# A change to a kernel

A Trainium2 kernel in Tile. Each change is traced through the code before it is run; then its result is given, and at the end why.

## The reference

~~~python
import math
import jax, jax.numpy as jnp
from jax import lax
import numpy as np
D_MODEL = 1024
BATCH = 1
SEQ = 1024
DEPTH = 1
PLE_DIM = 256
MIX_WIDTH = D_MODEL
ATTN_WIDTH = MIX_WIDTH // 2
SGU_WIDTH = MIX_WIDTH - ATTN_WIDTH
HEAD_DIM = 64
N_ATTN_HEADS = ATTN_WIDTH // HEAD_DIM
N_SGU_GROUPS = 4
SGU_GROUP_DIM = SGU_WIDTH // N_SGU_GROUPS
SGU_CHUNK = 128
DILATION_PAIRS = ((128, 1), (512, 4), (2048, 16))
QBLK = 128
D_FF = ((8 * D_MODEL + 3 * 256 - 1) // (3 * 256)) * 256
PROJ_COLS = 3 * ATTN_WIDTH + 2 * SGU_WIDTH
EPS = 1e-6
NEG = -1e30
kernel_name = "hybrid_dilated_attn_gmlp_block"
def rmsnorm(x, g):
    xf = x.astype(jnp.float32)
    y = xf * lax.rsqrt(jnp.mean(xf * xf, axis=-1, keepdims=True) + EPS)
    return (y * g.astype(jnp.float32)).astype(x.dtype)
def layernorm(x, g, b):
    xf = x.astype(jnp.float32)
    mu = jnp.mean(xf, axis=-1, keepdims=True)
    xc = xf - mu
    y = xc * lax.rsqrt(jnp.mean(xc * xc, axis=-1, keepdims=True) + EPS)
    return (y * g.astype(jnp.float32) + b.astype(jnp.float32)).astype(x.dtype)
def dilated_branch(q, k, v, slopes, window, dilation):
    B, H, S, hd = q.shape
    span = dilation * QBLK
    s_pad = -(-S // span) * span
    M = s_pad // dilation
    nb = M // QBLK
    n_steps = window // dilation
    pad = ((0, 0), (0, 0), (0, s_pad - S), (0, 0))
    def to_blocks(t):
        t = jnp.pad(t, pad).reshape(B, H, M, dilation, hd).transpose(0, 1, 3, 2, 4)
        return t.reshape(B, H, dilation, nb, QBLK, hd)
    def with_prev(t):
        prev = jnp.pad(t, ((0, 0), (0, 0), (0, 0), (1, 0), (0, 0), (0, 0)))[:, :, :, :-1]
        return jnp.concatenate([prev, t], axis=-2)
    qb = to_blocks(q)
    kc = with_prev(to_blocks(k))
    vc = with_prev(to_blocks(v))
    s = jnp.einsum('bhrnqc,bhrnkc->bhrnqk', qb, kc)
    qi = jnp.arange(QBLK)[:, None]
    ki = jnp.arange(2 * QBLK)[None, :]
    steps = QBLK + qi - ki
    blk = jnp.arange(nb)[:, None, None]
    valid = (steps >= 0) & (steps <= n_steps) & (blk * QBLK - QBLK + ki >= 0)
    dist = (jnp.clip(steps, 0, None) * dilation).astype(jnp.float32)
    bias = -slopes[:, None, None] * dist[None]
    s = s + bias[None, :, None, None]
    s = jnp.where(valid[None, None, None], s, NEG)
    mx = jnp.max(s, axis=-1, keepdims=True)
    e = jnp.exp(s - mx)
    den = jnp.sum(e, axis=-1)
    o = jnp.einsum('bhrnqk,bhrnkc->bhrnqc', e, vc) / den[..., None]
    lse = mx[..., 0] + jnp.log(den)
    o = o.reshape(B, H, dilation, M, hd).transpose(0, 1, 3, 2, 4).reshape(B, H, s_pad, hd)[:, :, :S]
    lse = lse.reshape(B, H, dilation, M).transpose(0, 1, 3, 2).reshape(B, H, s_pad)[:, :, :S]
    return o, lse
def dilated_attention(q, k, v):
    B, S, _ = q.shape
    dtype = q.dtype
    def heads(t):
        return t.reshape(B, S, N_ATTN_HEADS, HEAD_DIM).transpose(0, 2, 1, 3).astype(jnp.float32)
    qh = heads(q) * (HEAD_DIM ** -0.5)
    kh, vh = heads(k), heads(v)
    slopes = 2.0 ** (-8.0 * (jnp.arange(N_ATTN_HEADS, dtype=jnp.float32) + 1.0) / N_ATTN_HEADS)
    outs, lses = [], []
    for window, dilation in DILATION_PAIRS:
        o, l = dilated_branch(qh, kh, vh, slopes, window, dilation)
        outs.append(o)
        lses.append(l)
    w = jax.nn.softmax(jnp.stack(lses, axis=0), axis=0)
    out = jnp.sum(w[..., None] * jnp.stack(outs, axis=0), axis=0)
    return out.transpose(0, 2, 1, 3).reshape(B, S, ATTN_WIDTH).astype(dtype)
def spatial_gating(u, z, ln_g, ln_b, w_s, b_s):
    B, S, _ = u.shape
    nc = S // SGU_CHUNK
    u = jax.nn.gelu(u).reshape(B, S, N_SGU_GROUPS, SGU_GROUP_DIM)
    z = jax.nn.gelu(z).reshape(B, S, N_SGU_GROUPS, SGU_GROUP_DIM)
    z = layernorm(z, ln_g, ln_b)
    zc = z.reshape(B, nc, SGU_CHUNK, N_SGU_GROUPS, SGU_GROUP_DIM)
    causal = jnp.tril(jnp.ones((SGU_CHUNK, SGU_CHUNK), dtype=w_s.dtype))
    wm = w_s * causal[None]
    mixed = jnp.einsum('gij,bnjgc->bnigc', wm, zc) + b_s.T[None, None, :, :, None]
    out = u * mixed.reshape(B, S, N_SGU_GROUPS, SGU_GROUP_DIM)
    return out.reshape(B, S, SGU_WIDTH)
def setup_inputs(seed: int = 0) -> dict:
    key = jax.random.key(seed)
    ks = jax.random.split(key, 20)
    f32 = jnp.float32
    def nrm(k, shape, scale):
        return jax.random.normal(k, shape, f32) * scale
    def gain(k, shape):
        return 1.0 + 0.05 * jax.random.normal(k, shape, f32)
    L = DEPTH
    return {
        "x": jax.random.normal(ks[0], (BATCH, SEQ, D_MODEL), f32),
        "p": jax.random.normal(ks[1], (DEPTH, BATCH, SEQ, PLE_DIM), f32),
        "ln_pre_mix": gain(ks[2], (L, D_MODEL)),
        "w_in": nrm(ks[3], (L, D_MODEL, PROJ_COLS), D_MODEL ** -0.5),
        "sgu_ln_g": gain(ks[4], (L, SGU_GROUP_DIM)),
        "sgu_ln_b": nrm(ks[5], (L, SGU_GROUP_DIM), 0.02),
        "w_spatial": nrm(ks[6], (L, N_SGU_GROUPS, SGU_CHUNK, SGU_CHUNK), SGU_CHUNK ** -0.5),
        "b_spatial": gain(ks[7], (L, N_SGU_GROUPS, SGU_CHUNK)),
        "attn_out_norm": gain(ks[8], (L, ATTN_WIDTH)),
        "sgu_out_norm": gain(ks[9], (L, SGU_WIDTH)),
        "w_out": nrm(ks[10], (L, MIX_WIDTH, D_MODEL), MIX_WIDTH ** -0.5),
        "ln_post_mix": gain(ks[11], (L, D_MODEL)),
        "ln_pre_ffn": gain(ks[12], (L, D_MODEL)),
        "w_gate_up": nrm(ks[13], (L, D_MODEL, 2 * D_FF), D_MODEL ** -0.5),
        "w_down": nrm(ks[14], (L, D_FF, D_MODEL), D_FF ** -0.5),
        "ln_post_ffn": gain(ks[15], (L, D_MODEL)),
        "w_pe_gate": nrm(ks[16], (L, D_MODEL, D_MODEL), D_MODEL ** -0.5),
        "b_pe_gate": nrm(ks[17], (L, D_MODEL), 0.02),
        "w_pe_proj": nrm(ks[18], (L, PLE_DIM, D_MODEL), PLE_DIM ** -0.5),
    }
def reference(x, p, ln_pre_mix, w_in, sgu_ln_g, sgu_ln_b, w_spatial, b_spatial,
              attn_out_norm, sgu_out_norm, w_out, ln_post_mix, ln_pre_ffn, w_gate_up,
              w_down, ln_post_ffn, w_pe_gate, b_pe_gate, w_pe_proj):
    h = x
    splits = [ATTN_WIDTH, 2 * ATTN_WIDTH, 3 * ATTN_WIDTH, 3 * ATTN_WIDTH + SGU_WIDTH]
    for i in range(DEPTH):
        a = rmsnorm(h, ln_pre_mix[i])
        proj = a @ w_in[i]
        q, k, v, u, z = jnp.split(proj, splits, axis=-1)
        attn = dilated_attention(q, k, v)
        sgu = spatial_gating(u, z, sgu_ln_g[i], sgu_ln_b[i], w_spatial[i], b_spatial[i])
        groups = jnp.concatenate([rmsnorm(attn, attn_out_norm[i]),
                                  rmsnorm(sgu, sgu_out_norm[i])], axis=-1)
        mixed = groups @ w_out[i]
        h = h + rmsnorm(mixed, ln_post_mix[i])
        f = rmsnorm(h, ln_pre_ffn[i])
        g, up = jnp.split(f @ w_gate_up[i], 2, axis=-1)
        y = (jax.nn.silu(g) * up) @ w_down[i]
        h = h + rmsnorm(y, ln_post_ffn[i])
        gate = jax.nn.sigmoid(h @ w_pe_gate[i] + b_pe_gate[i])
        h = h + gate * (p[i] @ w_pe_proj[i])
    return h
_drawn_inputs = setup_inputs
def setup_inputs(seed=0):
    import zlib
    import numpy as np
    out = dict(_drawn_inputs(seed))
    spreads = {}
    factors = {'sgu_ln_g': 15.116, 'sgu_ln_b': 30.38, 'b_pe_gate': 29.152, 'b_spatial': 4.555}
    for name, (base, spread) in spreads.items():
        noise = np.random.default_rng([zlib.crc32(name.encode()), seed]).standard_normal(out[name].shape)
        drawn = base * np.exp(spread * noise) if base else spread * noise
        out[name] = __import__('jax').numpy.asarray(drawn.astype(out[name].dtype))
    for name, factor in factors.items():
        out[name] = (out[name] * factor).astype(out[name].dtype)
    return out
~~~

## The kernel

This version passes the check below.

~~~python
import heapq
from contextlib import ExitStack
import numpy as np
import concourse.bass as bass
import concourse.tile as tile
from concourse import mybir
from concourse._compat import with_exitstack
F32 = mybir.dt.float32
F32R = mybir.dt.float32r
AF = mybir.ActivationFunctionType
ALU = mybir.AluOpType
PSUM = bass.MemoryType.PSUM
P = 128
S = 1024
D = 1024
NT = S // P
KT = D // P
H = 8
HD = 64
AW = 512
FF = 2816
PLE = 256
EPS = 1e-6
NEG = -1e30
DILATIONS = ((128, 1), (512, 4), (2048, 16))
class Weave:
    def __init__(self):
        self.now, self.seq, self.heap = 0.0, 0, []
    def add(self, us):
        self.now += us
    def go(self, gen, after=0.0):
        self.seq += 1
        heapq.heappush(self.heap, (self.now + after, self.seq, gen))
    def pump(self):
        while self.heap and self.heap[0][0] <= self.now:
            _, _, gen = heapq.heappop(self.heap)
            wait = next(gen, None)
            if wait is not None:
                self.go(gen, wait)
    def tick(self, us):
        self.now += us
        self.pump()
    def need(self, ready):
        while not ready():
            self.now = max(self.now, self.heap[0][0])
            self.pump()
@with_exitstack
def hybrid_block(ctx: ExitStack, tc, a, out):
    nc = tc.nc
    mid = ctx.enter_context(tc.tile_pool(name="mid", bufs=50))
    sml = ctx.enter_context(tc.tile_pool(name="sml", bufs=9))
    cst = ctx.enter_context(tc.tile_pool(name="cst", bufs=1))
    tiny = ctx.enter_context(tc.tile_pool(name="tiny", bufs=16))
    psp = ctx.enter_context(tc.tile_pool(name="psp", bufs=8, space=PSUM))
    uid = [0]
    def nm(s):
        uid[0] += 1
        return f"{s}_{uid[0]}"
    def M(dt=F32, shape=(P, 1024)):
        return mid.tile(list(shape), dt, tag="m", name=nm("m"))
    def SM(dt=F32, shape=(P, 512)):
        return sml.tile(list(shape), dt, tag="s", name=nm("s"))
    def PB(shape=(P, 512)):
        return psp.tile(list(shape), F32, tag="p", name=nm("p"))
    def T1(n=1):
        return tiny.tile([P, 8], F32, tag="t", name=nm("t"))[:, :n]
    W = Weave()
    def f32(ap):
        return ap.bitcast(F32)
    def split_lo(lo, x, hi):
        nc.vector.tensor_tensor(out=lo, in0=x, in1=f32(hi), op=ALU.subtract)
    def rows(w, k0, nk, c0, ncol):
        return w[k0 * P : (k0 + nk) * P, c0 : c0 + ncol].rearrange("(k p) n -> p k n", p=P)
    w_in, w_out, w_gu, w_dn = (a[n][0] for n in ("w_in", "w_out", "w_gate_up", "w_down"))
    w_pg, w_pp = a["w_pe_gate"][0], a["w_pe_proj"][0]
    def piece_a(w, c0, kk):
        return (512, [rows(w, 4 * kk + 2 * i, 2, c0, 512) for i in range(2)])
    def piece_2(w, c0, c1):
        return (256, [[rows(w, 4 * i, 4, c, P) for c in (c0, c1)] for i in range(2)])
    def piece_r(w, k0):
        return (1024, [rows(w, k0 + i, 1, 0, 1024) for i in range(2)])
    def load_raw(piece):
        n, parts = piece
        raws = []
        for part in parts:
            raw = M()
            rv = raw.rearrange("p (k n) -> p k n", n=n)
            if isinstance(part, list):
                for i, src in enumerate(part):
                    nc.sync.dma_start(rv[:, :, i * P : (i + 1) * P], src)
            else:
                nc.sync.dma_start(rv, part)
            raws.append(raw)
        return raws
    yd = tc.dram_tile([FF, S], F32, name="yd")
    NG = FF // P // 2
    pieces = []
    for c0 in (1024, 2048, 1536):
        pieces += [piece_a(w_in, c0, kk) for kk in range(2)]
    pieces += [piece_2(w_in, p * P, AW + p * P) for p in range(4)]
    pieces += [piece_a(w_out, nh * 512, kk) for kk in (1, 0) for nh in range(2)]
    for g in range(NG):
        pieces += [piece_r(yd, 2 * g), piece_r(w_dn, 2 * g)]
    pieces.append(piece_r(w_pp, 0))
    pieces += [piece_a(w_pg, nh * 512, kk) for nh in range(2) for kk in range(2)]
    class Stream:
        def __init__(self):
            self.loaded, self.taken, self.ready = 0, 0, {}
        def load(self, delay=8.0):
            i = self.loaded
            self.loaded += 1
            W.go(self.split(i, load_raw(pieces[i]), pieces[i][0]), delay)
        def split(self, i, raws, n):
            got = []
            for raw in raws:
                hi, lo = M(F32R), M(F32R)
                for c in range(2):
                    cs = slice(512 * c, 512 * (c + 1))
                    nc.scalar.copy(hi[:, cs], raw[:, cs])
                    split_lo(lo[:, cs], raw[:, cs], hi[:, cs])
                    if c == 0 or raw is not raws[-1]:
                        yield 1.0
                got += [(hi[:, c : c + n], lo[:, c : c + n]) for c in range(0, 1024, n)]
            self.ready[i] = got
        def ahead(self, n, delay=8.0):
            while self.loaded < min(len(pieces), self.taken + n):
                self.load(delay)
        def take(self, n=1, look=1):
            self.ahead(n + look)
            got = []
            for _ in range(n):
                W.need(lambda: self.taken in self.ready)
                got.append(self.ready.pop(self.taken))
                self.taken += 1
            return got if n > 1 else got[0]
    stream = Stream()
    ident = cst.tile([P, P], F32, name="ident")
    fold = cst.tile([P, HD], F32, name="fold")
    mhalf = cst.tile([P, 8], F32, name="mhalf")
    nc.vector.memset(mhalf, -0.5)
    def bcast(tile_ap, src):
        nc.sync.dma_start(tile_ap, src.partition_broadcast(P))
    def rstd_from(ssq, n, count):
        r = T1(n)
        nc.gpsimd.tensor_scalar(
            out=r, in0=ssq, scalar1=1.0 / count, scalar2=EPS, op0=ALU.mult, op1=ALU.add
        )
        r2 = T1(n)
        nc.gpsimd.tensor_tensor(out=r2, in0=r, in1=mhalf[:, :n], op=ALU.pow)
        return r2
    def sumsq(x, junk):
        acc = T1()
        nc.scalar.activation(junk, x, AF.Square, accum_out=acc)
        return acc
    def norm_apply(dst, x, rstd, g):
        nc.vector.scalar_tensor_tensor(
            out=dst, in0=x, scalar=rstd, in1=g, op0=ALU.mult, op1=ALU.mult
        )
    def transpose_split(src, dst):
        for kk in range(src.shape[1] // 512):
            ps = PB((P, 4, P))
            for j in range(4):
                c = (4 * kk + j) * P
                nc.tensor.transpose(ps[:, j, :], src[:, c : c + P], ident)
            W.add(0.43)
            hi, lo = dst(kk)
            nc.scalar.copy(hi, ps)
            split_lo(lo, ps, hi)
    def mm3(ps, l, r, first, last):
        nc.tensor.matmul(ps, l[0], r[0], start=first, stop=False)
        nc.tensor.matmul(ps, l[0], r[1], start=False, stop=False)
        nc.tensor.matmul(ps, l[1], r[0], start=False, stop=last)
    def gemm(ps, terms):
        for i, (l, r) in enumerate(terms):
            mm3(ps, l, r, i == 0, i == len(terms) - 1)
            W.add(0.648)
            if i % 4 == 3 and i < len(terms) - 1:
                W.pump()
    class Feat:
        def __init__(self):
            self.t, self.done = {}, set()
        def tile(self, half, kp):
            if (half, kp) not in self.t:
                self.t[half, kp] = tuple(M(F32R, (P, 2, 512)) for _ in range(2))
            return self.t[half, kp]
        def fill(self, t, src):
            c = slice((t % 4) * P, (t % 4 + 1) * P)
            for kp in range(4):
                if kp % 2 == 0:
                    ps = PB((P, 4, P))
                    for j in range(4):
                        nc.tensor.transpose(ps[:, j, :], src[:, (2 * kp + j) * P : (2 * kp + j + 1) * P], ident)
                    W.add(0.43)
                v = ps[:, 2 * (kp % 2) : 2 * (kp % 2) + 2, :]
                hi, lo = self.tile(t // 4, kp)
                nc.scalar.copy(hi[:, :, c], v)
                split_lo(lo[:, :, c], v, hi[:, :, c])
            self.done.add(t)
        def need(self, *ts):
            W.need(lambda: all(t in self.done for t in ts))
        def tok(self, t, k):
            c = (t % 4) * P
            return tuple(x[:, k % 2, c : c + P] for x in self.tile(t // 4, k // 2))
        def wide(self, half, k):
            return tuple(x[:, k % 2, :] for x in self.tile(half, k // 2))
    def tok_terms(feat, t, wp):
        return [(feat.tok(t, k), wp[k // 4][k % 4]) for k in range(KT)]
    def feat_terms(feat, half, wp, c):
        return [(tuple(w[:, c] for w in wp[k]), feat.wide(half, k)) for k in range(KT)]
    x = a["x"][0]
    aT = Feat()
    g_pre = M()
    xts = {}
    def x_load(t):
        xts[t] = M()
        nc.sync.dma_start(xts[t], x[t * P : (t + 1) * P, :])
    def x_chain(t):
        xt = xts.pop(t)
        xn = M()
        rstd = rstd_from(sumsq(xt, xn), 1, D)
        norm_apply(xn, xt, rstd, g_pre)
        yield 3.0
        aT.fill(t, xn)
    ones = SM()[:1, :P]
    nc.vector.memset(ones, 1.0)
    g_raw = M()[:1, :]
    nc.sync.dma_start(g_raw, a["ln_pre_mix"])
    x_load(0)
    nc.sync.dma_start(ident, a["c_ident"])
    x_load(1)
    stream.load(4.0)
    x_load(2)
    x_load(3)
    stream.load(9.0)
    x_load(4)
    x_load(5)
    for c in range(2):
        ps = PB()
        nc.tensor.matmul(ps, ones, g_raw[:, c * 512 : (c + 1) * 512], start=True, stop=True)
        nc.scalar.copy(g_pre[:, c * 512 : (c + 1) * 512], ps)
    for t in range(4):
        W.go(x_chain(t), (0.0, 1.0, 3.0, 5.0)[t])
    lng = cst.tile([P, P], F32, name="lng")
    lnb = cst.tile([P, P], F32, name="lnb")
    bsp = cst.tile([P, 4], F32, name="bsp")
    wsp = SM(F32, (P, 4, P))
    wmT = cst.tile([P, 4, P], F32, name="wmT")
    brow = SM()[:4, :P]
    causal = SM()[:, :P]
    nc.sync.dma_start(causal, a["c_causal"])
    nc.sync.dma_start(fold, a["c_fold"])
    bcast(lng, a["sgu_ln_g"][0])
    bcast(lnb, a["sgu_ln_b"][0])
    nc.sync.dma_start(brow, a["b_spatial"][0])
    nc.sync.dma_start(wsp, a["w_spatial"][0].rearrange("g i j -> i g j"))
    def spatial_weights():
        ps = PB((P, 4, P))
        for g in range(4):
            nc.tensor.transpose(ps[:, g, :], wsp[:, g, :], ident)
        nc.vector.tensor_tensor(
            out=wmT, in0=ps, in1=causal.unsqueeze(1).to_broadcast([P, 4, P]), op=ALU.mult
        )
        pb = PB()[:, :4]
        nc.tensor.transpose(pb, brow, ident[:4, :4])
        nc.vector.tensor_copy(bsp, pb)
        W.add(0.5)
        return
        yield
    W.go(spatial_weights(), 20.0)
    vd = tc.dram_tile([S, AW], F32, name="vd")
    sgud = tc.dram_tile([S, AW], F32, name="sgud")
    stream.taken = 2
    for group in range(2):
        banks = [PB() for _ in range(4)]
        for kk in range(2):
            W.need(lambda: kk in stream.ready)
            wv = stream.ready[kk]
            for i in range(4):
                t = 4 * group + i
                aT.need(t)
                for k in range(4):
                    mm3(banks[i], aT.tok(t, 4 * kk + k), wv[k], kk + k == 0, 4 * kk + k == KT - 1)
                W.add(2.6)
                if group == 0 and kk == 0:
                    W.go(x_chain(t + 4), 8.0)
                    if t < 2:
                        x_load(t + 6)
                    else:
                        stream.load(8.0 + t)
                if group == 1 and kk == 0 and i > 1:
                    stream.load()
                if kk == 1:
                    v = SM()
                    nc.scalar.copy(v, banks[i])
                    nc.sync.dma_start(vd[t * P : (t + 1) * P, :], v)
                W.pump()
    del stream.ready[0], stream.ready[1]
    def z_chain(t, z):
        st = T1(8), T1(8), T1(8), T1(8)
        mv = T1(8).rearrange("p (g c) -> p g c", c=2)
        for g in range(4):
            nc.vector.bn_stats(st[g][:, :6], z[:, g, :])
        for g in range(4):
            nc.vector.bn_aggr(mv[:, g, :], st[g][:, :6])
        rs = rstd_from(mv[:, :, 1], 4, 1.0)
        yield 2.0
        for g in range(4):
            nc.vector.tensor_scalar(
                out=z[:, g, :], in0=z[:, g, :], scalar1=mv[:, g, 0:1], scalar2=rs[:, g : g + 1],
                op0=ALU.subtract, op1=ALU.mult,
            )
        nc.vector.tensor_tensor(out=z, in0=z, in1=lng.unsqueeze(1).to_broadcast([P, 4, P]), op=ALU.mult)
        nc.vector.tensor_tensor(out=z, in0=z, in1=lnb.unsqueeze(1).to_broadcast([P, 4, P]), op=ALU.add)
    def mix_chain(t, z, u):
        ps = PB((P, 4, P))
        for g in range(4):
            nc.tensor.matmul(ps[:, g, :], wmT[:, g, :], z[:, g, :], start=True, stop=True)
        W.add(0.9)
        for g in range(4):
            ug = u[:, g * P : (g + 1) * P]
            nc.vector.scalar_tensor_tensor(
                out=ug, in0=ps[:, g, :], scalar=bsp[:, g : g + 1], in1=ug, op0=ALU.add, op1=ALU.mult
            )
        nc.sync.dma_start(sgud[t * P : (t + 1) * P, :], u)
        return
        yield
    wz = stream.take(2, 2)
    wu = stream.take(2, 1)
    for t in range(NT):
        z = SM(F32, (P, 4, P))
        ps = PB()
        gemm(ps, tok_terms(aT, t, wz))
        nc.scalar.activation(z.rearrange("p g c -> p (g c)"), ps, AF.Gelu_apprx_tanh)
        W.go(z_chain(t, z), 0.5)
        ps = PB()
        u = SM()
        gemm(ps, tok_terms(aT, t, wu))
        nc.scalar.activation(u, ps, AF.Gelu_apprx_tanh)
        W.go(mix_chain(t, z, u), 3.0)
        W.pump()
    qk = {}
    def project_qk(pr):
        wp = stream.take(1, 1 if pr < 3 else 2)
        hl = [(M(F32R), M(F32R)) for _ in range(2)]
        for half in range(2):
            cs = slice(half * 512, (half + 1) * 512)
            for n in range(2):
                hi, lo = hl[n]
                ps = PB()
                gemm(ps, feat_terms(aT, half, wp, slice(n * P, (n + 1) * P)))
                sc = HD**-0.5 if n == 0 else 1.0
                nc.scalar.mul(hi[:, cs], ps, sc)
                nc.vector.scalar_tensor_tensor(
                    out=lo[:, cs], in0=ps, scalar=sc, in1=f32(hi[:, cs]),
                    op0=ALU.mult, op1=ALU.subtract,
                )
                W.pump()
        qk[pr] = hl
    att = [M(F32, (P, 2, AW)) for _ in range(4)]
    den = cst.tile([P, H, NT], F32, name="den")
    rden = cst.tile([P, H, NT], F32, name="rden")
    nc.vector.memset(den, 0.0)
    units_left = {t: 4 for t in range(4)}
    after_block = {}
    pairs_out = {}
    def unit(pr, hh, Pq, vhl, bias):
        h = 2 * pr + hh
        (qh, ql), (kh, kl) = qk[pr]
        r = slice(hh * HD, (hh + 1) * HD)
        es = []
        for i in (2 * Pq, 2 * Pq + 1):
            n = P * (i + 1)
            e = M()
            qs = slice(i * P, (i + 1) * P)
            prev = None
            for c0 in range(0, n, 512):
                c1 = min(n, c0 + 512)
                ps = PB()[:, : c1 - c0]
                nc.tensor.matmul(ps, qh[r, qs], kh[r, c0:c1], start=True, stop=False)
                nc.tensor.matmul(ps, qh[r, qs], kl[r, c0:c1], start=False, stop=False)
                nc.tensor.matmul(ps, ql[r, qs], kh[r, c0:c1], start=False, stop=True)
                W.add(3 * max(0.1, 0.216 * (c1 - c0) / 512))
                m = T1()
                o = (7 - i) * P
                nc.vector.tensor_tensor_reduce(
                    out=e[:, c0:c1], in0=ps, in1=bias[:, o + c0 : o + c1], scale=-1.0,
                    scalar=3.0e38 if prev is None else prev, op0=ALU.add, op1=ALU.min, accum_out=m,
                )
                prev = m
            nc.scalar.activation(
                e[:, :n], e[:, :n], AF.Exp, bias=prev, scale=-1.0, accum_out=den[:, h, i : i + 1]
            )
            es.append(e)
            yield 0.3
        yield 3.0
        nj = 2 * Pq + 2
        po = PB()[:, :256]
        todo = []
        def av():
            b, eh, el = todo.pop(0)
            for jj in range(2):
                j = 2 * b + jj
                lone = j == nj - 1
                for s, ee in ((0, eh), (1, el)):
                    nc.tensor.matmul(
                        po[:, P:] if lone else po, vhl[:, j, :],
                        ee[:, jj, :P] if lone else ee[:, jj, :],
                        start=(j == 0 and s == 0), stop=(lone and s == 1),
                    )
                    W.add(0.107)
        for b in range(nj // 2):
            ps = PB((P, 2, 256))
            for jj in range(2):
                j = 2 * b + jj
                lone = j == nj - 1
                for ii in range(1 if lone else 0, 2):
                    c = (ii if not lone else 0) * P
                    nc.tensor.transpose(ps[:, jj, c : c + P], es[ii][:, j * P : (j + 1) * P], ident)
            W.add(0.4)
            w = 512 if b < nj // 2 - 1 else 384
            fl = lambda z: z.rearrange("p a b -> p (a b)")[:, :w]
            eh, el = SM(F32R, (P, 2, 256)), SM(F32R, (P, 2, 256))
            nc.scalar.copy(fl(eh), fl(ps))
            split_lo(fl(el), fl(ps), fl(eh))
            todo.append((b, eh, el))
            yield 0.8
            if len(todo) > 1:
                av()
        yield 1.0
        av()
        oT = M()[:, :256]
        nc.scalar.copy(oT, po)
        yield 1.0
        if (pr, Pq) not in pairs_out:
            pairs_out[pr, Pq] = PB((P, 2, 2, HD))
        pt = pairs_out[pr, Pq]
        for ii in range(2):
            nc.tensor.matmul(pt[:, ii, hh, :], oT[:, ii * P : (ii + 1) * P], fold, start=True, stop=True)
        W.add(0.3)
        t0 = 2 * Pq
        nc.vector.reciprocal(rden[:, h, t0 : t0 + 2], den[:, h, t0 : t0 + 2])
        dst = att[Pq][:, :, h * HD : (h + 1) * HD]
        nc.vector.tensor_tensor(
            out=dst, in0=pt[:, :, hh, :],
            in1=rden[:, h, t0 : t0 + 2].unsqueeze(2).to_broadcast([P, 2, HD]), op=ALU.mult,
        )
        done_units.add((pr, hh, Pq))
        if h == H - 1:
            after_block[Pq]()
    done_units = set()
    def attention(ratio):
        for pr in range(4):
            while pr not in qk:
                yield 1.0
            v = M(F32, (P, 8, P))
            nc.sync.dma_start(
                v, vd[:, pr * P : (pr + 1) * P].rearrange("(j p) c -> p j c", p=P)
            )
            biases, vhls = [], []
            for hh in range(2):
                b = M()
                nc.sync.dma_start(b, a["c_bias"][2 * pr + hh])
                biases.append(b)
            yield 5.0
            for hh in range(2):
                vhl = M(F32R, (P, 8, P))
                src = v[:, :, hh * HD : (hh + 1) * HD]
                nc.scalar.copy(vhl[:, :, 0:HD], src)
                split_lo(vhl[:, :, HD:], src, vhl[:, :, 0:HD])
                vhls.append(vhl)
            for Pq in range(4):
                for hh in range(2):
                    W.go(unit(pr, hh, Pq, vhls[hh], biases[hh]))
                    yield ratio * (0.9 + 1.35 * Pq)
    project_qk(0)
    W.go(attention(1.8))
    for pr in range(1, 4):
        project_qk(pr)
    g_out, g_post, g_ffn = M(), M(), M()
    bcast(g_out[:, :AW], a["attn_out_norm"][0])
    bcast(g_out[:, AW:], a["sgu_out_norm"][0])
    h1d = tc.dram_tile([S, D], F32, name="h1d")
    gs, ga = {}, {}
    def group_chain(t, v, c, dst):
        xn = SM()
        rstd = rstd_from(sumsq(v, xn), 1, AW)
        norm_apply(xn, v, rstd, g_out[:, c])
        yield 3.0
        hl = M(F32R, (P, 2, 4, P))
        transpose_split(xn, lambda kk: (hl[:, 0], hl[:, 1]))
        dst[t] = hl
    def sgu_chain(t):
        u = SM()
        nc.sync.dma_start(u, sgud[t * P : (t + 1) * P, :])
        yield 4.0
        yield from group_chain(t, u, slice(AW, D), gs)
    def half_terms(hl, wp):
        return [((hl[:, 0, k], hl[:, 1, k]), wp[k]) for k in range(4)]
    def attn_done(Pq):
        def run():
            for tt in range(2):
                W.go(group_chain(2 * Pq + tt, att[Pq][:, tt, :], slice(0, AW), ga), 0.5 + tt)
        return run
    for Pq in range(4):
        after_block[Pq] = attn_done(Pq)
    W.go(sgu_chain(0))
    W.go(sgu_chain(1))
    part = [M() for _ in range(NT)]
    ws = stream.take(2, 1)
    for t in range(NT):
        W.need(lambda: t in gs)
        if t + 2 < NT:
            W.go(sgu_chain(t + 2))
        hl = gs.pop(t)
        for nh in range(2):
            ps = PB()
            gemm(ps, half_terms(hl, ws[nh]))
            nc.scalar.copy(part[t][:, nh * 512 : (nh + 1) * 512], ps)
            W.pump()
    bcast(g_post, a["ln_post_mix"][0])
    bcast(g_ffn, a["ln_pre_ffn"][0])
    F = {}
    f_done = set()
    def F_tile(q, kp):
        if (q, kp) not in F:
            F[q, kp] = tuple(M(F32R, (P, 2, 512)) for _ in range(2))
        return F[q, kp]
    def F_fill(q, t, src):
        c = slice(t * P, (t + 1) * P)
        ps = PB((P, 4, P))
        for j in range(4):
            nc.tensor.transpose(ps[:, j, :], src[:, j * P : (j + 1) * P], ident)
        W.add(0.43)
        for i in range(2):
            hi, lo = F_tile(q, i)
            v = ps[:, 2 * i : 2 * i + 2, :]
            nc.scalar.copy(hi[:, :, c], v)
            split_lo(lo[:, :, c], v, hi[:, :, c])
    def token_sum(x, y, op=ALU.add):
        r = SM()
        nc.gpsimd.tensor_tensor(out=r, in0=x, in1=y, op=op)
        return r
    LO, HI = slice(0, 512), slice(512, 1024)
    def h_chain(t, xt):
        m = part[t]
        f = M()
        rstd = rstd_from(sumsq(m, f), 1, D)
        norm_apply(m, m, rstd, g_post)
        nc.vector.tensor_tensor(out=m, in0=m, in1=xt, op=ALU.add)
        nc.sync.dma_start(h1d[t * P : (t + 1) * P, :], m)
        yield 5.0
        rstd = rstd_from(sumsq(m, f), 1, D)
        norm_apply(m, m, rstd, g_ffn)
        if t < 4:
            s5 = token_sum(m[:, LO], m[:, HI])
            yield 5.0
            F_fill(3, t, m[:, LO])
            yield 0.5
            F_fill(5, t, s5)
        else:
            f0 = part[t - 4]
            s2 = token_sum(m[:, LO], m[:, HI])
            s1 = token_sum(f0[:, LO], m[:, HI])
            yield 5.0
            F_fill(4, t - 4, m[:, HI])
            yield 0.5
            F_fill(2, t - 4, s2)
            s6 = token_sum(m[:, LO], f0[:, LO], ALU.subtract)
            yield 0.5
            F_fill(1, t - 4, s1)
            s7 = token_sum(f0[:, HI], m[:, HI], ALU.subtract)
            yield 0.5
            F_fill(6, t - 4, s6)
            yield 0.5
            F_fill(7, t - 4, s7)
        f_done.add(t)
    NN = FF // P
    EARLY = 3
    ORDER = (3, 5, 4, 2, 1, 6, 7)
    t_order = [(n, q) for n in range(EARLY) for q in (3, 5)]
    t_order += [(n, q) for n in range(EARLY) for q in ORDER[2:]]
    t_order += [(n, q) for n in range(EARLY, NN) for q in ORDER]
    t_ready, t_raw, t_used = {}, {}, [0]
    def t_load(n):
        if n < NN and n not in t_raw:
            t_raw[n] = load_raw(piece_2(w_gu, n * P, FF + n * P))
    def t_chain(limit):
        for i, (n, q) in enumerate(t_order):
            while i - t_used[0] >= limit[0]:
                yield 0.5
            if n not in t_raw:
                t_load(n)
                yield 8.0
            if q == 4 and n >= EARLY - 1 or (n, q) == (0, 3):
                t_load(n + 1)
            blk = [[r.rearrange("p (k n) -> p k n", n=2 * P)[:, :, m * P : (m + 1) * P] for m in range(2)] for r in t_raw[n]]
            (w11, w12), (w21, w22) = blk
            x = {2: w11, 5: w22}.get(q)
            if x is None:
                y, z, op = {
                    1: (w11, w22, ALU.add), 3: (w12, w22, ALU.subtract), 4: (w21, w11, ALU.subtract),
                    6: (w11, w12, ALU.add), 7: (w21, w22, ALU.add),
                }[q]
                x = SM(F32, (P, 4, P))
                nc.gpsimd.tensor_tensor(out=x, in0=y, in1=z, op=op)
                yield 1.0
            hl = M(F32R, (P, 2, 4, P))
            nc.scalar.copy(hl[:, 0], x)
            split_lo(hl[:, 1], x, hl[:, 0])
            t_ready[n, q] = hl
            yield 0.8
    t_limit = [6]
    wa = stream.take(2, 0)
    for t in range(NT):
        W.need(lambda: t in ga)
        if t == 2:
            W.go(t_chain(t_limit))
        hl = ga.pop(t)
        xt = M()
        nc.sync.dma_start(xt, x[t * P : (t + 1) * P, :])
        for nh in range(2):
            ps = PB()
            gemm(ps, half_terms(hl, wa[nh]))
            dst = part[t][:, nh * 512 : (nh + 1) * 512]
            nc.vector.tensor_tensor(out=dst, in0=ps, in1=dst, op=ALU.add)
            W.pump()
        W.go(h_chain(t, xt), 0.5)
    def product(n, q):
        W.need(lambda: (n, q) in t_ready)
        hl = t_ready.pop((n, q))
        t_used[0] += 1
        ps = PB()
        gemm(ps, [
            ((hl[:, 0, k], hl[:, 1, k]), tuple(f[:, k % 2, :] for f in F[q, k // 2])) for k in range(4)
        ])
        W.pump()
        return ps
    def tt(out, x, y, op=ALU.add):
        nc.vector.tensor_tensor(out=out, in0=x, in1=y, op=op)
    early = {}
    def products_35(n):
        up0, up1 = SM(), SM()
        nc.scalar.copy(up1, product(n, 3))
        m5 = product(n, 5)
        tt(up0, m5, up1)
        early[n] = (m5, up0, up1)
    def glu(n, half, gate, up):
        nc.scalar.activation(gate, gate, AF.Silu)
        tt(up, gate, up, ALU.mult)
        nc.sync.dma_start(yd[n * P : (n + 1) * P, half * 512 : (half + 1) * 512], up)
    def gate_up(n):
        if n not in early:
            products_35(n)
        m5, up0, up1 = early.pop(n)
        gate0, gate1 = SM(), SM()
        nc.scalar.copy(gate1, product(n, 4))
        tt(gate0, gate1, m5, ALU.subtract)
        m2 = product(n, 2)
        tt(gate1, m2, gate1)
        tt(up1, up1, m2, ALU.subtract)
        m1 = product(n, 1)
        tt(gate0, m1, gate0)
        tt(up1, m1, up1)
        tt(up1, product(n, 6), up1)
        glu(n, 1, gate1, up1)
        tt(gate0, product(n, 7), gate0)
        glu(n, 0, gate0, up0)
    W.need(lambda: all(t in f_done for t in range(4)))
    for n in range(EARLY):
        products_35(n)
    W.need(lambda: len(f_done) == NT)
    t_limit[0] = 8
    for n in range(NN):
        if n >= NN - 2:
            stream.ahead(n - NN + 3)
        gate_up(n)
    acc = [None] * NT
    def down(gs_):
        ops = stream.take(2 * len(gs_), min(4, 2 * len(gs_)))
        for t in range(NT):
            ts = slice(t * P, (t + 1) * P)
            if gs_[0] == 0:
                acc[t] = M()
            for nh in range(2):
                cs = slice(nh * 512, (nh + 1) * 512)
                ps = PB()
                gemm(ps, [
                    (tuple(v[:, ts] for v in ops[2 * i][k]), tuple(v[:, cs] for v in ops[2 * i + 1][k]))
                    for i in range(len(gs_)) for k in range(2)
                ])
                dst = acc[t][:, cs]
                if gs_[0] == 0:
                    nc.vector.tensor_copy(dst, ps)
                else:
                    tt(dst, ps, dst)
                W.pump()
            if gs_[-1] == NG - 1:
                W.go(ffn_out(t), 0.5)
    p = a["p"][0][0]
    h2s = {}
    embedded = [0]
    gains = []
    def ffn_out(t):
        y = acc[t]
        g_pf = gains[0]
        h1 = M()
        nc.sync.dma_start(h1, h1d[t * P : (t + 1) * P, :])
        junk = M()
        rstd = rstd_from(sumsq(y, junk), 1, D)
        norm_apply(y, y, rstd, g_pf)
        tt(y, y, h1)
        yield 5.0
        while t > embedded[0] + 2:
            yield 1.0
        hT = M(F32R, (P, 8, P)), M(F32R, (P, 8, P))
        transpose_split(y, lambda kk: tuple(v[:, 4 * kk : 4 * kk + 4] for v in hT))
        h2s[t] = (y, hT)
    def embed_prep():
        for src in ("ln_post_ffn", "b_pe_gate"):
            g = M()
            bcast(g, a[src][0])
            gains.append(g)
    pT = []
    def p_chain():
        pT.extend((M(F32R), M(F32R)) for _ in range(2))
        for t in range(0, NT, 2):
            pt = SM()
            nc.sync.dma_start(
                pt.rearrange("p (t c) -> p t c", t=2),
                p[t * P : (t + 2) * P, :].rearrange("(t p) c -> p t c", p=P),
            )
            yield 5.0
            ps = PB((P, 4, P))
            for k in range(2):
                for i in range(2):
                    c = i * PLE + k * P
                    nc.tensor.transpose(ps[:, 2 * k + i, :], pt[:, c : c + P], ident)
            W.add(0.43)
            for k in range(2):
                v = ps[:, 2 * k : 2 * k + 2, :].rearrange("p t c -> p (t c)")
                hi, lo = (w[:, t * P : (t + 2) * P] for w in pT[k])
                nc.scalar.copy(hi, v)
                split_lo(lo, v, hi)
    for g in range(0, NG - 1, 2):
        if g == NG - 3:
            embed_prep()
        down([g, g + 1])
    W.go(p_chain())
    down([NG - 1])
    wpp = stream.take(1, 1)
    pps = {}
    for t in range(NT):
        ts = slice(t * P, (t + 1) * P)
        pps[t] = M()
        for nh in range(2):
            cs = slice(nh * 512, (nh + 1) * 512)
            ps = PB()
            gemm(ps, [(tuple(v[:, ts] for v in pT[k]), tuple(v[:, cs] for v in wpp[k])) for k in range(2)])
            nc.scalar.copy(pps[t][:, cs], ps)
            W.pump()
        stream.ahead(min(4, 1 + t // 2))
    wpg = stream.take(4, 0)
    b_pe = gains[1]
    for t in range(NT):
        W.need(lambda: t in h2s)
        h2, hT = h2s[t]
        ts = slice(t * P, (t + 1) * P)
        for nh in range(2):
            cs = slice(nh * 512, (nh + 1) * 512)
            ps = PB()
            gemm(ps, [((hT[0][:, k], hT[1][:, k]), wpg[2 * nh + k // 4][k % 4]) for k in range(KT)])
            gate = SM()
            tt(gate, ps, b_pe[:, cs])
            nc.scalar.activation(gate, gate, AF.Sigmoid)
            tt(gate, pps[t][:, cs], gate, ALU.mult)
            tt(gate, gate, h2[:, cs])
            nc.sync.dma_start(out[0][ts, cs], gate)
            W.pump()
        embedded[0] = t + 1
def shape_constants():
    row = np.arange(P)[:, None]
    col = np.arange(S)[None, :]
    dist = row + (S - P) - col
    count = sum(
        ((dist >= 0) & (dist % d == 0) & (dist <= w)).astype(np.int64) for w, d in DILATIONS
    )
    logc = np.where(count > 0, np.log(np.maximum(count, 1)), NEG)
    slopes = 2.0 ** -(np.arange(H) + 1.0)
    return {
        "c_causal": np.triu(np.ones((P, P), np.float32)),
        "c_ident": np.eye(P, dtype=np.float32),
        "c_fold": np.tile(np.eye(HD), (2, 1)).astype(np.float32),
        "c_bias": (logc - slopes[:, None, None] * dist).astype(np.float32),
    }
_INS = ['x', 'p', 'ln_pre_mix', 'w_in', 'sgu_ln_g', 'sgu_ln_b', 'w_spatial', 'b_spatial',
        'attn_out_norm', 'sgu_out_norm', 'w_out', 'ln_post_mix', 'ln_pre_ffn', 'w_gate_up',
        'w_down', 'ln_post_ffn', 'w_pe_gate', 'b_pe_gate', 'w_pe_proj']
def kernel(**inputs):
    import concourse.bacc as bacc
    from concourse.bass_utils import run_bass_kernel_spmd
    nc = bacc.Bacc("TRN2", target_bir_lowering=False, num_devices=1, dynamic_dma_scratch_size=1024)
    arrays, aps = {}, {}
    given = {n: np.ascontiguousarray(inputs[n]) for n in _INS}
    given.update(shape_constants())
    for name, v in given.items():
        arrays[f"in_{name}"] = v
        aps[name] = nc.dram_tensor(f"in_{name}", v.shape, mybir.dt.from_np(v.dtype), kind="ExternalInput").ap()
    out = nc.dram_tensor("out_0", (1, S, D), F32, kind="ExternalOutput").ap()
    with tile.TileContext(nc) as tc:
        hybrid_block(tc, aps, out)
    r = run_bass_kernel_spmd(nc, [arrays], core_ids=[0])
    return r.results[0]["out_0"]
~~~

## The check

Each version is built for the chip and then run in the instruction-level simulator with its race detector on. The run must end, and the outputs must be finite and agree with the reference within bounds. A version can fail by a data race, a semaphore race, a deadlock, NaN or inf, wrong values, a read of memory that it has not written, or a refusal by the build. The simulator fills memory that was never written with NaN and refuses most reads of bytes that still belong to an earlier tile. Tile gives a tile its slot at its first write; tiles of one tag take their slots in the order in which the code first writes them, while other ready work may be reordered; a deadlock over slots is found when the kernel is built.

## Change 1, to the kernel above

~~~diff
--- before.py
+++ after.py
@@ -47,8 +47,8 @@
 @with_exitstack
 def hybrid_block(ctx: ExitStack, tc, a, out):
     nc = tc.nc
-    mid = ctx.enter_context(tc.tile_pool(name="mid", bufs=50))
-    sml = ctx.enter_context(tc.tile_pool(name="sml", bufs=9))
+    mid = ctx.enter_context(tc.tile_pool(name="mid", bufs=47))
+    sml = ctx.enter_context(tc.tile_pool(name="sml", bufs=14))
     cst = ctx.enter_context(tc.tile_pool(name="cst", bufs=1))
     tiny = ctx.enter_context(tc.tile_pool(name="tiny", bufs=16))
     psp = ctx.enter_context(tc.tile_pool(name="psp", bufs=8, space=PSUM))
@@ -92,15 +92,12 @@
                 nc.sync.dma_start(rv, part)
             raws.append(raw)
         return raws
-    yd = tc.dram_tile([FF, S], F32, name="yd")
     NG = FF // P // 2
     pieces = []
     for c0 in (1024, 2048, 1536):
         pieces += [piece_a(w_in, c0, kk) for kk in range(2)]
     pieces += [piece_2(w_in, p * P, AW + p * P) for p in range(4)]
     pieces += [piece_a(w_out, nh * 512, kk) for kk in (1, 0) for nh in range(2)]
-    for g in range(NG):
-        pieces += [piece_r(yd, 2 * g), piece_r(w_dn, 2 * g)]
     pieces.append(piece_r(w_pp, 0))
     pieces += [piece_a(w_pg, nh * 512, kk) for nh in range(2) for kk in range(2)]
     class Stream:
@@ -644,10 +641,28 @@
         m5 = product(n, 5)
         tt(up0, m5, up1)
         early[n] = (m5, up0, up1)
+    sd = tc.dram_tile([7, NG, P, 512], F32, name="sd")
+    y_even = []
+    def put(q, g, v):
+        nc.sync.dma_start(sd[q - 1, g], v)
     def glu(n, half, gate, up):
         nc.scalar.activation(gate, gate, AF.Silu)
         tt(up, gate, up, ALU.mult)
-        nc.sync.dma_start(yd[n * P : (n + 1) * P, half * 512 : (half + 1) * 512], up)
+    def glu_sums(n, y0, y1):
+        if n % 2 == 0:
+            y_even[:] = [y0, y1]
+            put(3, n // 2, y0)
+            return
+        g = n // 2
+        e0, e1 = y_even
+        s1, s2, s5 = SM(), SM(), SM()
+        sums = ((1, s1, e0, y1, ALU.add), (2, s2, e1, y1, ALU.add), (5, s5, e0, y0, ALU.add),
+                (6, e1, e1, e0, ALU.subtract), (7, y0, y0, y1, ALU.subtract))
+        put(4, g, y1)
+        for q, dst, u, v, op in sums:
+            nc.gpsimd.tensor_tensor(out=dst, in0=u, in1=v, op=op)
+            put(q, g, dst)
+            yield 1.0
     def gate_up(n):
         if n not in early:
             products_35(n)
@@ -665,37 +680,61 @@
         glu(n, 1, gate1, up1)
         tt(gate0, product(n, 7), gate0)
         glu(n, 0, gate0, up0)
+        W.go(glu_sums(n, up0, up1), 2.0)
+    d_slots = [(q, g) for q in (5, 3, 2, 4, 1, 7, 6) for g in range(NG)]
+    d_ready, d_used, d_raw, w_raw, w_loaded = {}, [0], {}, {}, set()
+    LEAD = 6
+    BLOCKS = {1: ((0, 0), (1, 1), ALU.add), 2: ((0, 0),), 3: ((0, 1), (1, 1), ALU.subtract),
+              4: ((1, 0), (0, 0), ALU.subtract), 5: ((1, 1),), 6: ((0, 0), (0, 1), ALU.add),
+              7: ((1, 0), (1, 1), ALU.add)}
+    def d_load():
+        for i, (q, g) in enumerate(d_slots):
+            while i - d_used[0] >= LEAD + 4:
+                yield 0.7
+            for j, m in BLOCKS[q][:2]:
+                if (g, j) not in w_raw:
+                    w_raw[g, j] = M()
+                if (g, j, m) not in w_loaded:
+                    w_loaded.add((g, j, m))
+                    cs = slice(m * 512, (m + 1) * 512)
+                    nc.sync.dma_start(w_raw[g, j][:, cs], w_dn[(2 * g + j) * P : (2 * g + j + 1) * P, cs])
+            if g % 2 == 0:
+                r = M(F32, (P, 2, 512))
+                n = min(2, NG - g)
+                nc.sync.dma_start(r[:, :n], sd[q - 1, g : g + n].rearrange("g p c -> p g c"))
+                for k in range(n):
+                    d_raw[q, g + k] = r[:, k]
+    def d_chain():
+        yield 6.0
+        for i, (q, g) in enumerate(d_slots):
+            while i - d_used[0] >= LEAD or (q, g) not in d_raw:
+                yield 0.5
+            ops = BLOCKS[q]
+            b = [w_raw[g, j][:, m * 512 : (m + 1) * 512] for j, m in ops[:2]]
+            if len(b) == 2:
+                x = SM()
+                nc.gpsimd.tensor_tensor(out=x, in0=b[0], in1=b[1], op=ops[2])
+            else:
+                x = b[0]
+            sv, tv = M(F32R, (P, 2, 512)), M(F32R, (P, 2, 512))
+            y = d_raw.pop((q, g))
+            nc.scalar.copy(sv[:, 0], y)
+            split_lo(sv[:, 1], y, sv[:, 0])
+            yield 0.8
+            nc.scalar.copy(tv[:, 0], x)
+            split_lo(tv[:, 1], x, tv[:, 0])
+            d_ready[q, g] = (sv, tv)
     W.need(lambda: all(t in f_done for t in range(4)))
     for n in range(EARLY):
         products_35(n)
     W.need(lambda: len(f_done) == NT)
     t_limit[0] = 8
     for n in range(NN):
-        if n >= NN - 2:
-            stream.ahead(n - NN + 3)
+        if n == NN - 1:
+            W.go(d_load())
+            W.go(d_chain())
         gate_up(n)
-    acc = [None] * NT
-    def down(gs_):
-        ops = stream.take(2 * len(gs_), min(4, 2 * len(gs_)))
-        for t in range(NT):
-            ts = slice(t * P, (t + 1) * P)
-            if gs_[0] == 0:
-                acc[t] = M()
-            for nh in range(2):
-                cs = slice(nh * 512, (nh + 1) * 512)
-                ps = PB()
-                gemm(ps, [
-                    (tuple(v[:, ts] for v in ops[2 * i][k]), tuple(v[:, cs] for v in ops[2 * i + 1][k]))
-                    for i in range(len(gs_)) for k in range(2)
-                ])
-                dst = acc[t][:, cs]
-                if gs_[0] == 0:
-                    nc.vector.tensor_copy(dst, ps)
-                else:
-                    tt(dst, ps, dst)
-                W.pump()
-            if gs_[-1] == NG - 1:
-                W.go(ffn_out(t), 0.5)
+    acc = {}
     p = a["p"][0][0]
     h2s = {}
     embedded = [0]
@@ -741,12 +780,41 @@
                 hi, lo = (w[:, t * P : (t + 2) * P] for w in pT[k])
                 nc.scalar.copy(hi, v)
                 split_lo(lo, v, hi)
-    for g in range(0, NG - 1, 2):
-        if g == NG - 3:
-            embed_prep()
-        down([g, g + 1])
+    def gather(t, m, ps, sign=1):
+        dst = acc[t][:, m * 512 : (m + 1) * 512]
+        if (t, m) not in touched:
+            touched.add((t, m))
+            nc.scalar.mul(dst, ps, float(sign))
+        elif sign > 0:
+            tt(dst, ps, dst)
+        else:
+            tt(dst, dst, ps, ALU.subtract)
+    touched = set()
+    USES = {5: ((0, 1, 1), (0, 0, -1)), 3: ((0, 1, 1), (1, 1, 1)), 2: ((1, 0, 1), (1, 1, -1)),
+            4: ((0, 0, 1), (1, 0, 1)), 1: ((0, 0, 1), (1, 1, 1)), 7: ((0, 0, 1),), 6: ((1, 1, 1),)}
+    for t in range(NT):
+        acc[t] = M()
+    for i, (q, g) in enumerate(d_slots):
+        if g == 0:
+            banks = [PB() for _ in range(4)]
+            if q == 4:
+                embed_prep()
+        W.need(lambda: (q, g) in d_ready)
+        sv, tv = d_ready.pop((q, g))
+        d_used[0] += 1
+        for b in range(4):
+            mm3(
+                banks[b], tuple(sv[:, h, b * P : (b + 1) * P] for h in range(2)),
+                (tv[:, 0], tv[:, 1]), g == 0, g == NG - 1,
+            )
+            if g == NG - 1:
+                for half, m, sign in USES[q]:
+                    gather(4 * half + b, m, banks[b], sign)
+                if q in (7, 6):
+                    W.go(ffn_out(b + (4 if q == 6 else 0)), 1.0)
+            if b % 2:
+                W.tick(1.296)
     W.go(p_chain())
-    down([NG - 1])
     wpp = stream.take(1, 1)
     pps = {}
     for t in range(NT):
~~~

### Trace

1. The diff, hunk by hunk.
 - Pools: `mid` goes from 50 to 47 and `sml` from 9 to 14.
 - `yd` and its `piece_r` stream pieces are removed.
 - A DRAM tile `sd[7, NG, P, 512]` is added, with `put` and `glu_sums`; `glu` no longer stores.
 - `gate_up` ends with `W.go(glu_sums(n, up0, up1), 2.0)`.
 - `d_load` and `d_chain` fill `w_raw` (tag m), `d_raw`, and `sv`, `tv` (tag m); `x` uses tag s.
 - At `n == NN - 1` both generators start before `gate_up(21)`.
 - `down` becomes seven products over 11 groups into four PSUM banks, with `gather` into `acc`.

2. Space. A `mid` tile is 4 KiB and an `sml` tile 2 KiB. Before: 200 + 18 = 218 KiB. After: 188 + 28 = 216 KiB. The total shrinks, so it closes.

3. Algebra. Take A11=e0, A12=y0, A21=e1, A22=y1, with B indexed (parity j, column half m).
 - Left operands: q=1 e0+y1, q=2 e1+y1, q=3 e0, q=4 y1, q=5 e0+y0, q=6 e1-e0, q=7 y0-y1.
 - `BLOCKS`: 1 B11+B22, 2 B11, 3 B12-B22, 4 B21-B11, 5 B22, 6 B11+B12, 7 B21+B22. These are Strassen's seven products.
 - `USES`: C11 = -M5+M4+M1+M7, C12 = M5+M3, C21 = M2+M4, C22 = M3-M2+M1+M6. Correct.
 - First touches: q=5 touches (0,1) with sign +1, then (0,0) with -1 through `nc.scalar.mul(dst, ps, float(sign))`. q=3 first touches (1,1) and q=2 first touches (1,0), both with +1. All signs hold.

4. In-place sums. `(6, e1, e1, e0)` runs after s2 has read e1, and `(7, y0, y0, y1)` runs after s5 has read y0. `e0, e1 = y_even` is taken when the odd generator starts, before the next even one overwrites the list. The operands are SBUF only, so GpSimd may run them. Closed.

5. PSUM groups. Each bank gets `start` only at g == 0 and `stop` at g == 10. Two live tiles never share a bank, so no first matmul clears another group's bits; the Trainium skill's "PSUM — Partial Sum Buffer" gives the clearing region as one bank by the written quadrants. Four banks of eight are held. Closed.

6. Slots of tag m in the new phase. During q=4: `w_raw` 22, `acc` 8, gains 2, `sv`/`tv` up to 13, `r` 3 or 4. That makes 48 or 49 against 47. Does it lock? The surplus is the operand backlog. Matmuls of the current slot need no new m tile, since the banks and operands already exist, so they can run and release `sv` and `tv` while the load waits. No cycle follows here. The older phases ran with 50 slots and now have 47; their exact peak depends on generator timing and is not formed here, so some risk remains.

7. Slots of tag s. Around gate_up(2): e0, e1, y0, y1, one sum, early up tiles 2, gates 2, one x. That is 10 of 14. Closed.

8. Who writes `sd` before each read? Tile takes dependencies in the order in which code is traced, so the generator clock decides. Is `sd[q-1, g]` always written before `d_load` reads it?
 - At T0, n=21, `W.go(d_load())` is queued. `gate_up(21)` has seven products, each adding 4 × 0.648 = 2.592 and pumping once.
 - The first pump, at T0+2.6, runs `d_load`. With `d_used[0]` = 0 and `LEAD + 4` = 10, it handles i = 0..9, which is (5,0)..(5,9). Reads are at g = 0, 2, 4, 6, 8; the last is `sd[4, 8:10]`.
 - Group 9 comes from n=18 and 19. `glu_sums(19)` finished during gate_up(20), whose seven pumps cover its six steps. These reads are safe.
 - `d_load` then stops at i = 10, which is (5,10), and polls every 0.7.

9. Group 10 needs n=20 and n=21. `glu_sums(21)` is queued only after `gate_up(21)`, at time T, for T+2.0. Its `put(5, 10, s5)` is the third sum, after two `yield 1.0` steps, so not before T+4.

10. What wakes `d_load` for i = 10? Only `d_used[0] += 1`. Is (5,0) ready at T?
 - `d_chain` first runs at T0+2.6 and yields 6.0, waking at T0+8.6. The pump at 10.4 writes `sv` of slot 0, and the pump at 13.0 writes `tv` and sets `d_ready[5, 0]`.
 - At T = T0+18.1 it is ready, so `W.need` does not advance the clock. Any extra clock advance inside gate_up(21) only makes it ready sooner relative to T.

11. First trip of the new loop, i=0: `d_used[0]` becomes 1. Matmuls for b = 0 and 1 are traced, then `W.tick(1.296)` sets now to T+1.296 and pumps.
 - `d_load` is due by T+0.7, so it is popped. 10 - 1 = 9 < 10 leaves the while loop.
 - g = 10 is even, so `n = min(2, NG - g)` = 1 and `nc.sync.dma_start(r[:, :n], sd[q - 1, g : g + n]...)` is traced as a read of `sd[4, 10]`.
 - `glu_sums(21)` is due at T+2.0 and is not popped.

12. Could another line have written `sd[4, 10]`? `glu_sums(20)` writes only `put(3, 10, y0)`, which is `sd[2, 10]`. No other store names `sd`. The read therefore precedes the only write in traced order. Tile can order the later write after the read, but nothing can put the write first.

13. Does a condition guard it? `d_chain` tests only `(q, g) not in d_raw`, which the premature load satisfies. `d_load` tests only the distance from `d_used`. Nothing tests that the sums are done. The values flow into `sv` of slot (5,10), the last group of M5, and from there into C12 and C11.

14. Other q at g = 10: (3,10) is i=21, needing d_used ≥ 12, many ticks later. The later products are safe too. Only (5,10) is early.

15. Weighing. The algebra, banks and space hold. The read of `sd[4, 10]` before its first write is fixed by the generator clock on every build. Tile orders both accesses, so it is no race. The bytes are unwritten DRAM, filled with NaN, so NaN is the alternative label for the same fault. A slot deadlock from 47 `mid` slots in the unchanged phases is possible but not shown. The forecast is a read of never-written memory.

Verdict before the run: it reads memory that it has not written, or goes out of bounds (chance of passing: 5 in 100).

### Result

The version produced NaN or inf.

~~~text
NonfiniteError: sd_4981 has 65536 nan elements, 100%
~~~

## Trying a fix

Steps 8 to 12 of the trace found this fault. The 65536 nan elements, 100%, are 128 × 512, the single block `sd[4, 10]` that `d_load` reads at i = 10 before `put(5, 10, s5)`. A repair must hold each read until every block in it has been stored, whatever the generator clock says.

~~~diff
--- before.py
+++ after.py
@@ -644,6 +644,8 @@
     sd = tc.dram_tile([7, NG, P, 512], F32, name="sd")
     y_even = []
+    stored = set()
     def put(q, g, v):
         nc.sync.dma_start(sd[q - 1, g], v)
+        stored.add((q, g))
     def glu(n, half, gate, up):
         nc.scalar.activation(gate, gate, AF.Silu)
@@ -700,6 +702,8 @@
                     nc.sync.dma_start(w_raw[g, j][:, cs], w_dn[(2 * g + j) * P : (2 * g + j + 1) * P, cs])
             if g % 2 == 0:
+                n = min(2, NG - g)
+                while any((q, g + k) not in stored for k in range(n)):
+                    yield 0.5
                 r = M(F32, (P, 2, 512))
-                n = min(2, NG - g)
                 nc.sync.dma_start(r[:, :n], sd[q - 1, g : g + n].rearrange("g p c -> p g c"))
                 for k in range(n):
~~~

Every read of `sd` is now traced after its stores, for all seven q. `glu_sums(21)` needs nothing from `d_load`, so the polling ends, and the store of (5, 10) comes around T+5.2, before `d_chain` may ask for i = 10. The wait holds no new tile; pool sizes stay at 47 and 14. Remaining risk: the shifted order of tag m writes, or a tail fault that the NaN hid. Chance of passing: 80 in 100.

The patched version passed the check.

The run confirms the cure at all seven values of q, since every transfer from `sd` now waits until its blocks are in `stored`; the patched version was not run on a chip. The wait holds back what `d_load` issues from that point on, and keeps the pools and the seven products. It passed with them, so the build found no slot deadlock.

## Why change 1 failed

The deciding rule is that Tile's dependencies follow the accesses as traced, so a store traced after a load of the same bytes can only be ordered behind it. Before the change, the products of `down` were traced after `glu` had stored to `yd` directly. On a chip the last group of product 5 would use whatever bytes DRAM held, and `USES[5]` feeds them into both column halves of tokens 0 to 511.

The trace in hindsight. Step 11 decided it, with steps 9 and 12, which hold: 1.296 falls before 2.0, and no other store reaches that block.

Step 13 is false in "`d_chain` tests only": its loop also tests `i - d_used[0] >= LEAD`. That says nothing about the store either, so the conclusion stands.

Step 6 is false in "`sv`/`tv` up to 13". The guard allows six prepared slots beside the one in use, 7 × 2 = 14. The demand stays above 47 either way, so the question that the step asks is the same.

Steps 6 and 15 left a slot deadlock in `mid` open. The failing version reached the simulator, so its build found none, and the patched version keeps the pool sizes and passes. The peak of the older phases stays uncounted.

To carry over. When a change stages data through a DRAM tile with generators run by a simulated clock, check that each load is traced after the stores of all its bytes. A lead count alone does not ensure that; a flag set where the store is traced is one way to do so. Trace the last group first, since its store is queued latest.
